# A change to a kernel

A Trainium2 kernel in Tile. Each change is traced through the code before it is run; then its result is given, and at the end why.

## The reference

~~~python
import math
import jax, jax.numpy as jnp
from jax import lax
import numpy as np
D_MODEL = 1024
BATCH = 1
SEQ = 1024
DEPTH = 1
D_BRANCH = D_MODEL
N_BRANCH = 3
CONV_K = 31
HGRN_HEAD = 128
HGRN_HEADS = D_BRANCH // HGRN_HEAD
HGRN_CHUNK = 64
FOX_HEAD = 64
FOX_HEADS = D_BRANCH // FOX_HEAD
Q_BLOCK = 128
EPS = 1e-6
SPLIT_SIZES = (D_BRANCH, D_BRANCH, D_BRANCH,
               D_BRANCH, D_BRANCH, D_BRANCH, D_BRANCH,
               D_BRANCH, D_BRANCH, D_BRANCH, D_BRANCH, FOX_HEADS,
               N_BRANCH * D_MODEL)
N_IN = sum(SPLIT_SIZES)
kernel_name = 'hybrid_conv_hgrn2_fox_gated'
def rms_norm(x, g):
    xf = x.astype(jnp.float32)
    y = xf * lax.rsqrt(jnp.mean(xf * xf, axis=-1, keepdims=True) + EPS)
    return (y * g.astype(jnp.float32)).astype(x.dtype)
def layer_norm(x, g, b):
    xf = x.astype(jnp.float32)
    mu = jnp.mean(xf, axis=-1, keepdims=True)
    var = jnp.mean(jnp.square(xf - mu), axis=-1, keepdims=True)
    y = (xf - mu) * lax.rsqrt(var + EPS)
    return (y * g.astype(jnp.float32) + b.astype(jnp.float32)).astype(x.dtype)
def conformer_conv(val, glu_gate, conv_w, conv_b, ln_g, ln_b):
    u = val * jax.nn.sigmoid(glu_gate)
    y = lax.conv_general_dilated(
        u, conv_w[:, None, :].astype(u.dtype), window_strides=(1,),
        padding=[(CONV_K - 1, 0)],
        dimension_numbers=('NWC', 'WIO', 'NWC'),
        feature_group_count=D_BRANCH) + conv_b
    return jax.nn.silu(layer_norm(y, ln_g, ln_b))
def hgrn2(q, f_pre, i, lb, norm_g):
    B, S, _ = q.shape
    H, Dh, C = HGRN_HEADS, HGRN_HEAD, HGRN_CHUNK
    nc = S // C
    f32 = jnp.float32
    qf = jax.nn.silu(q.astype(f32))
    z = f_pre.astype(f32)
    lbf = lb.astype(f32)
    f = lbf + (1.0 - lbf) * jax.nn.sigmoid(z)
    k = 1.0 - f
    log_f = jnp.logaddexp(jnp.log(lbf), jnp.log1p(-lbf) + jax.nn.log_sigmoid(z))
    v = i.astype(f32)
    def to_chunks(t):
        return t.reshape(B, nc, C, H, Dh).transpose(1, 0, 3, 2, 4)
    causal = jnp.tril(jnp.ones((C, C), dtype=bool))
    def step(state, xs):
        qc, kc, vc, gc = xs
        b = jnp.cumsum(gc, axis=2)
        diff = b[:, :, :, None, :] - b[:, :, None, :, :]
        decay = jnp.exp(jnp.where(causal[:, :, None], diff, -jnp.inf))
        scores = jnp.einsum('bhtd,bhsd,bhtsd->bhts', qc, kc, decay)
        o = (jnp.einsum('bhts,bhsv->bhtv', scores, vc)
             + jnp.einsum('bhtd,bhdv->bhtv', qc * jnp.exp(b), state))
        b_last = b[:, :, -1:, :]
        new_state = (jnp.exp(b_last[:, :, 0, :])[..., None] * state
                     + jnp.einsum('bhsd,bhsv->bhdv', kc * jnp.exp(b_last - b), vc))
        return new_state, o
    s0 = jnp.zeros((B, H, Dh, Dh), f32)
    _, o = lax.scan(step, s0, (to_chunks(qf), to_chunks(k), to_chunks(v), to_chunks(log_f)))
    o = o.transpose(1, 0, 3, 2, 4).reshape(B, S, H, Dh)
    o = o * lax.rsqrt(jnp.mean(o * o, axis=-1, keepdims=True) + EPS)
    o = o * norm_g.astype(f32).reshape(H, Dh)
    return o.reshape(B, S, D_BRANCH).astype(q.dtype)
def forgetting_attention(q, k, v, f_logit, qn_g, kn_g):
    B, S, _ = q.shape
    H, Dh = FOX_HEADS, FOX_HEAD
    f32 = jnp.float32
    qh = rms_norm(q.reshape(B, S, H, Dh), qn_g).transpose(0, 2, 1, 3)
    kh = rms_norm(k.reshape(B, S, H, Dh), kn_g).transpose(0, 2, 1, 3)
    vh = v.reshape(B, S, H, Dh).transpose(0, 2, 1, 3)
    F = jnp.cumsum(jax.nn.log_sigmoid(f_logit.astype(f32)), axis=1).transpose(0, 2, 1)
    nb = S // Q_BLOCK
    q_blocks = qh.reshape(B, H, nb, Q_BLOCK, Dh).transpose(2, 0, 1, 3, 4)
    F_blocks = F.reshape(B, H, nb, Q_BLOCK).transpose(2, 0, 1, 3)
    key_pos = jnp.arange(S)
    scale = 1.0 / math.sqrt(Dh)
    def block(args):
        qb, Fb, blk = args
        logits = jnp.einsum('bhqd,bhkd->bhqk', qb, kh).astype(f32) * scale
        logits = logits + Fb[..., None] - F[:, :, None, :]
        q_pos = blk * Q_BLOCK + jnp.arange(Q_BLOCK)
        logits = jnp.where(key_pos[None, :] <= q_pos[:, None], logits, -jnp.inf)
        p = jax.nn.softmax(logits, axis=-1).astype(vh.dtype)
        return jnp.einsum('bhqk,bhkd->bhqd', p, vh)
    out = lax.map(block, (q_blocks, F_blocks, jnp.arange(nb)))
    return out.transpose(1, 0, 3, 2, 4).reshape(B, S, D_BRANCH)
def setup_inputs(seed: int = 0) -> dict:
    key = jax.random.key(seed)
    ks = jax.random.split(key, 15)
    nrm = jax.random.normal
    return {
        'x': nrm(ks[0], (BATCH, SEQ, D_MODEL), jnp.float32),
        'norm_g': 1.0 + 0.02 * nrm(ks[1], (DEPTH, D_MODEL), jnp.float32),
        'w_in': nrm(ks[2], (DEPTH, D_MODEL, N_IN), jnp.float32) * D_MODEL ** -0.5,
        'conv_w': nrm(ks[3], (DEPTH, CONV_K, D_BRANCH), jnp.float32) * CONV_K ** -0.5,
        'conv_b': 0.02 * nrm(ks[4], (DEPTH, D_BRANCH), jnp.float32),
        'conv_ln_g': 1.0 + 0.02 * nrm(ks[5], (DEPTH, D_BRANCH), jnp.float32),
        'conv_ln_b': 0.02 * nrm(ks[6], (DEPTH, D_BRANCH), jnp.float32),
        'hgrn_lb_logits': 0.5 * nrm(ks[7], (DEPTH, D_BRANCH), jnp.float32),
        'hgrn_norm_g': 1.0 + 0.02 * nrm(ks[8], (DEPTH, D_BRANCH), jnp.float32),
        'fox_f_bias': 2.0 + 0.1 * nrm(ks[9], (DEPTH, FOX_HEADS), jnp.float32),
        'fox_qn_g': 1.0 + 0.02 * nrm(ks[10], (DEPTH, FOX_HEAD), jnp.float32),
        'fox_kn_g': 1.0 + 0.02 * nrm(ks[11], (DEPTH, FOX_HEAD), jnp.float32),
        'w_branch': nrm(ks[12], (DEPTH, N_BRANCH, D_BRANCH, D_MODEL), jnp.float32) * D_BRANCH ** -0.5,
        'w_out': nrm(ks[13], (DEPTH, D_MODEL, D_MODEL), jnp.float32) * (0.5 * D_MODEL ** -0.5),
    }
def reference(x, norm_g, w_in, conv_w, conv_b, conv_ln_g, conv_ln_b, hgrn_lb_logits,
              hgrn_norm_g, fox_f_bias, fox_qn_g, fox_kn_g, w_branch, w_out):
    B, S, _ = x.shape
    split_points = np.cumsum(SPLIT_SIZES)[:-1].tolist()
    p = jax.nn.softmax(hgrn_lb_logits.astype(jnp.float32), axis=0)
    cum = jnp.cumsum(p, axis=0)
    lower_bounds = cum - cum[0:1]
    for l in range(DEPTH):
        h = rms_norm(x, norm_g[l])
        proj = jnp.einsum('bsd,dn->bsn', h, w_in[l])
        (a_val, a_glu, a_gate, b_q, b_f, b_i, b_gate,
         c_q, c_k, c_v, c_gate, c_f, merge) = jnp.split(proj, split_points, axis=-1)
        ya = conformer_conv(a_val, a_glu, conv_w[l], conv_b[l], conv_ln_g[l], conv_ln_b[l]) * jax.nn.silu(a_gate)
        yb = hgrn2(b_q, b_f, b_i, lower_bounds[l], hgrn_norm_g[l]) * jax.nn.silu(b_gate)
        yc = forgetting_attention(c_q, c_k, c_v, c_f + fox_f_bias[l], fox_qn_g[l], fox_kn_g[l]) * jax.nn.silu(c_gate)
        branches = jnp.stack([ya, yb, yc], axis=2)
        branch_d = jnp.einsum('bskc,kcd->bskd', branches, w_branch[l])
        gates = jax.nn.sigmoid(merge.reshape(B, S, N_BRANCH, D_MODEL))
        mixed = jnp.sum(gates * branch_d, axis=2)
        x = x + jnp.einsum('bsd,de->bse', mixed, w_out[l])
    return x
_drawn_inputs = setup_inputs
def setup_inputs(seed=0):
    import zlib
    import numpy as np
    out = dict(_drawn_inputs(seed))
    spreads = {}
    factors = {'norm_g': 8.0,
     'conv_b': 32.439,
     'conv_ln_g': 48.739,
     'conv_ln_b': 48.325,
     'hgrn_norm_g': 37.629,
     'fox_f_bias': 8.0,
     'fox_qn_g': 8.0,
     'fox_kn_g': 8.0}
    for name, (base, spread) in spreads.items():
        noise = np.random.default_rng([zlib.crc32(name.encode()), seed]).standard_normal(out[name].shape)
        drawn = base * np.exp(spread * noise) if base else spread * noise
        out[name] = __import__('jax').numpy.asarray(drawn.astype(out[name].dtype))
    for name, factor in factors.items():
        out[name] = (out[name] * factor).astype(out[name].dtype)
    return out
~~~

## The kernel

This version passes the check below. Parts that the changes do not touch are left out, as marked.

~~~python
from contextlib import ExitStack
import concourse.bass as bass
import concourse.bass_isa as bass_isa
import concourse.tile as tile
from concourse import mybir
from concourse.masks import make_identity
F32 = mybir.dt.float32
F32R = mybir.dt.float32r
UI32 = mybir.dt.uint32
AF = mybir.ActivationFunctionType
ALU = mybir.AluOpType
PSUM = bass.MemoryType.PSUM
DRAM = bass.MemoryType.DRAM
AX = mybir.AxisListType.X
RMAX = bass_isa.ReduceOp.max
RADD = bass_isa.ReduceOp.add
P = 128
S = 1024
H2 = 512
KT = 8
EPS = 1e-6
NEG = -1e30
FW = 1056
NF1 = 10
NF2 = 8
RES = 5
HP = 300
NLB = 3
OGY = 3500.0
OGZ = 500.0
HGY = 300.0
ATY = 2500.0
OC = 1
OW = S - OC * P
OAT = 4
AHC = 3
ORD = "a0b1c"
AHB = 2
MASKNS = 400.0
ATTLAG = 0.0
NWARM = 16
class Free:
    def __init__(self):
        self.late, self.early, self.slot = [], [], {}
        self.count = 0
    def add(self, pool, n, name, early):
        (self.early if early else self.late).extend((pool, f"{name}{i}", early) for i in range(n))
    def n(self, late=False):
        return len(self.late) + (0 if late else len(self.early))
    def get(self, late=False, dt=F32):
        s = self.early.pop(0) if self.early and not late else self.late.pop(0)
        self.count += 1
        t = s[0].tile([P, FW], dt, name=f"{s[1]}_{self.count}", tag=s[1], bufs=1)
        self.slot[id(t)] = (s, t)
        return t
    def put(self, *ts):
        for t in ts:
            s = self.slot.pop(id(t))[0]
            (self.early if s[2] else self.late).append(s)
class Co:
    def __init__(self, gen, name):
        self.gen, self.name = gen, name
        self.last = 0.0
        self.ready = 0.0
        self.cond = None
        self.dve = False
class Sched:
    MARGIN = 1700.0
    def __init__(self, nc):
        self.nc = nc
        self.t = {"pe": 0.0, "act": 0.0, "dve": 0.0, "pool": 0.0}
        self.cos = []
        self.cur = None
        self.lin = None
        self.table = "-"
    def use(self, e, ns):
        c = self.cur
        s = max(self.t[e], c.last)
        self.t[e] = c.last = s + ns
    def mm(self, out, lhsT, rhs, start, stop, ns):
        if self.cur is self.lin:
            self.t["pe"] += ns
            self.cur.last = self.t["pe"]
        else:
            self.use("pe", ns)
        self.nc.tensor.matmul(out, lhsT=lhsT, rhs=rhs, start=start, stop=stop)
    def tr(self, out, in_, ident):
        self.use("pe", 110)
        self.nc.tensor.transpose(out, in_, ident)
    def act(self, out, in_, func, **kw):
        ns = 0.833 * in_.free_size() + 100 + 93 * (len(kw) > 0)
        want = {AF.Exp: "e", AF.Ln: "l", AF.Sigmoid: "s", AF.Tanh: "es"}.get(func)
        if want is not None and self.table not in want:
            self.table = want[0]
            ns += 1283
        self.use("act", ns)
        return self.nc.scalar.activation(out, in_, func, **kw)
    def tt(self, out, a, b, op):
        self.use("dve", 1.04 * out.free_size() + 65)
        self.nc.vector.tensor_tensor(out=out, in0=a, in1=b, op=op)
    def stt(self, out, a, s, b, op0, op1):
        self.use("dve", 1.04 * out.free_size() + 65)
        self.nc.vector.scalar_tensor_tensor(out=out, in0=a, scalar=s, in1=b, op0=op0, op1=op1)
    def ts(self, out, a, s1, s2, op0, op1):
        self.use("dve", 0.6 * out.free_size() + 65)
        self.nc.vector.tensor_scalar(out=out, in0=a, scalar1=s1, scalar2=s2, op0=op0, op1=op1)
    def cp(self, out, in_):
        self.use("dve", 0.6 * out.free_size() + 65)
        self.nc.vector.tensor_copy(out, in_)
    def pred(self, out, mask, data):
        self.use("dve", 1.04 * out.free_size() + 90)
        self.nc.vector.copy_predicated(out, mask, data)
    def start(self, gen, name, dve=False):
        c = Co(gen, name)
        c.dve = dve
        c.last = c.ready = self.cur.last if self.cur is not None else 0.0
        self.cos.append(c)
        return c
# ... lines 119 to 161 left out
def build(tc, x, norm_g, w_in, conv_w, conv_b, ln_g, ln_b, hgrn_g, f_bias, qn_g, kn_g,
# ... lines 163 to 171 left out
    const = ctx.enter_context(tc.tile_pool(name="const", bufs=1))
    wpool = ctx.enter_context(tc.tile_pool(name="wpool", bufs=2))
    f1pool = ctx.enter_context(tc.tile_pool(name="f1", bufs=1))
    psum = ctx.enter_context(tc.tile_pool(name="psum", bufs=2, space=PSUM))
    dram = ctx.enter_context(tc.tile_pool(name="dram", bufs=1, space=DRAM))
    hctx = ExitStack()
    hpool = hctx.enter_context(tc.tile_pool(name="hpool", bufs=1, side="right"))
    p1ctx, yctx = ExitStack(), ExitStack()
    banks = [psum.tile([P, H2], F32, name=f"bank{i}", bufs=1) for i in range(8)]
    lbanks, xbanks = banks[:NLB], banks[NLB:]
    def ps_lin():
        lbanks.append(lbanks.pop(0))
        return lbanks[-1]
    def bget(n):
        if len(xbanks) < n:
            yield lambda: len(xbanks) >= n
        return [xbanks.pop(0) for _ in range(n)]
    def bput(*ts):
        xbanks.extend(ts)
    ident = const.tile([P, P], F32, name="ident")
    make_identity(nc, ident)
    eps_t = const.tile([P, 1], F32, name="eps_t")
    nc.vector.memset(eps_t, EPS)
    warm = const.tile([P, 1], F32, name="warm")
    nc.scalar.activation(warm, eps_t, AF.Sqrt)
    eps4_t = const.tile([P, 1], F32, name="eps4_t")
    nc.vector.memset(eps4_t, 4 * EPS)
    one_t = const.tile([P, 1], F32, name="one_t")
    nc.vector.memset(one_t, 1.0)
    ones_bd = const.tile([P, P], F32R, name="ones_bd")
# ... lines 202 to 204 left out
    lvl = {m: const.tile([P, 192], F32, name=f"lvl{m}") for m in (2, 8)}
    lvl1 = const.tile([P, 64], F32, name="lvl1")
    vecs = const.tile([P, KT, 35], F32, name="vecs")
    taps = const.tile([P, KT, 31], F32, name="taps")
    lnh = const.tile([P, KT, 2], F32, name="lnh")
    ghalf = const.tile([P, KT, 1], F32, name="ghalf")
    gq = const.tile([P, 1], F32, name="gq")
    gk = const.tile([P, 1], F32, name="gk")
    fb = const.tile([16, 1], F32, name="fb")
    negF = const.tile([P, KT, 16], F32, name="negF")
    rk = const.tile([P, 2, KT, 2], F32, name="rk")
    sm = const.tile([P, 168], F32, name="sm")
    ss = const.tile([P, KT, 4], F32, name="ss")
    dgs = [const.tile([P, P], F32, name=f"dg{i}") for i in range(2)]
    for m in (2, 8):
        g = P // (4 * m)
        nc.gpsimd.memset(lvl[m], 1.0)
        lv = lvl[m].rearrange("p (g c) -> p g c", g=g)
        off = 0
        for j in range(3):
            w = (3 - j) * m
            v = lv[:, :, off:off + w]
            nc.gpsimd.affine_select(out=v, in_=v, pattern=[[-4 * m, g], [0, w]],
                                    compare_op=ALU.is_ge, fill=0.0, base=-j * m,
                                    channel_multiplier=1)
            nc.gpsimd.affine_select(out=v, in_=v, pattern=[[4 * m, g], [0, w]],
                                    compare_op=ALU.is_ge, fill=0.0, base=(j + 1) * m - 1,
                                    channel_multiplier=-1)
            off += w
    nc.gpsimd.memset(lvl1, 1.0)
    nc.gpsimd.affine_select(out=lvl1, in_=lvl1, pattern=[[-2, 64]], compare_op=ALU.is_equal,
                            fill=0.0, base=0, channel_multiplier=1)
    F = Free()
    F.add(f1pool, NF1, "fa", False)
    f2pool = p1ctx.enter_context(tc.tile_pool(name="f2", bufs=1))
    F.add(f2pool, NF2, "fb", True)
    Qst = [f2pool.tile([P, S], F32R, name=f"qst{h}") for h in range(2)]
    Khi = [f2pool.tile([P, S], F32R, name=f"khi{h}") for h in range(2)]
    Klo = [f2pool.tile([P, S], F32R, name=f"klo{h}") for h in range(2)]
    Gt = [f2pool.tile([P, 2 * KT, 96], F32, name=f"gt{h}") for h in range(2)]
    nc.vector.memset(Klo[0][64:128].bitcast(F32), 0.0)
    nc.vector.memset(Klo[1][0:64].bitcast(F32), 0.0)
    ydram = {b: dram.tile([KT, P, S], F32, name=f"y{b}") for b in "bc"}
    zdram = dram.tile([KT, P, S], F32, name="zdram")
    mdram = dram.tile([KT, P, S], F32, name="mdram")
    def need(n, late=False):
        return lambda: F.n(late) >= n
    def fput(*ts):
        F.put(*ts)
    class Job:
        def __init__(self, src, X, done, pre=None, narrow=False):
            self.src, self.X, self.done, self.pre, self.narrow = src, X, done, pre, narrow
            self.raw = self.hi = self.lo = None
    def fetch(j):
        j.raw = wpool.tile([P, KT, P], F32, name="wraw", tag="wraw", bufs=2)
        nc.sync.dma_start(out=j.raw, in_=j.src.rearrange("(k p) c -> p k c", p=P))
    def split(j, eng=nc.vector, pin=lambda ins: ins):
        j.hi = wpool.tile([P, KT, P], F32R, name="whi", tag="whi", bufs=2)
        if j.narrow:
            pin(nc.scalar.activation(j.hi, j.raw, AF.Copy))
            pin(eng.tensor_tensor(out=j.hi[:, :, 32:48], in0=j.raw[:, :, 0:16],
                                  in1=j.hi[:, :, 0:16].bitcast(F32), op=ALU.subtract))
            return
        j.lo = wpool.tile([P, KT, P], F32R, name="wlo", tag="wlo", bufs=2)
        with tc.high_priority(0 if sc.lin is None else HP):
            pin(nc.scalar.activation(j.hi, j.raw, AF.Copy))
            pin(eng.tensor_tensor(out=j.lo, in0=j.raw, in1=j.hi.bitcast(F32), op=ALU.subtract))
        sc.t["act"] += 950
        sc.t["dve"] += 1130
    def lin(jobs, hooks):
        seq = [(0, 0), (1, 0), (0, 1), (1, 1)] + [(n, h) for n in range(2, len(jobs)) for h in (0, 1)]
        for m, (n, half) in enumerate(seq):
# ... lines 277 to 280 left out
            for i in {0: (), 3: (2,)}.get(m, (n + 1,) if n > 1 and not half else ()):
                if i < len(jobs):
                    split(jobs[i])
            if not half and j.pre is not None:
                yield from j.pre()
            X = j.X()
# ... lines 287 to 302 left out
    def halves(a):
        if F.n() < 1:
            yield need(1)
        t = F.get(dt=F32R)
        hi, lo = t[:, 0:H2], t[:, H2:S]
        sc.act(hi, a, AF.Copy)
        sc.tt(lo, a, hi.bitcast(F32), ALU.subtract)
        return t, hi, lo
    def new_pair(c):
        return {"c": c}
    busy = {"K": False, "Q": False, "G": False}
    NEWTON = (-0.0625, 0.1875)
# ... lines 315 to 336 left out
    def fgate2():
        yield
        b = fg["F"]
        pt, = yield from bget(1)
        for k in range(KT):
            sc.tr(pt[:, k * 16:(k + 1) * 16], b[0:16, k * P:(k + 1) * P], ident[0:16, 0:16])
        sc.act(negF, pt[:, 0:128].rearrange("p (k h) -> p k h", k=KT), AF.Copy, scale=-1.0)
        fput(b)
        bput(pt)
    def q_pre(st):
        def f():
            yield need(2 + RES)
            st["qg"], st["sq"] = F.get(), F.get()
        return f
    def q_done(st):
        def f(half, hs, ps):
            sc.act(st["qg"][:, hs], ps, AF.Identity, scale=gq)
            sc.act(st["sq"][:, hs], ps, AF.Square)
        return f
    def k_pre(st):
        def f():
            yield lambda: F.n() >= 2 + RES and not busy["K"]
            busy["K"] = True
            st["sk"], st["y0"] = F.get(), F.get()
        return f
    def k_done(st):
        def f(half, hs, ps):
            for h in range(2):
                a = slice(h * 64, h * 64 + 64)
                b = slice(64 - h * 64, 128 - h * 64)
                sc.act(Khi[h][a, hs], ps[a, :], AF.Copy, scale=gk[a])
                sc.act(Khi[h][b, hs], ps[a, :], AF.Copy, scale=gk[a])
                sc.stt(Klo[h][a, hs], ps[a, :], gk[a], Khi[h][a, hs].bitcast(F32),
                       ALU.mult, ALU.subtract)
            sc.act(st["sk"][:, hs], ps, AF.Copy)
            if half == 1:
                sc.start(qkprep(st), f"qk{st['c']}")
# ... lines 374 to 430 left out
    def v_pre(st):
        def f():
            yield need(2 + RES)
            st["vT"], st["V"] = F.get(), F.get()
        return f
    def v_done(st, tag, cb):
        def f(half, hs, ps):
            sc.act(st["vT"][:, hs], ps, AF.Copy)
            if half == 1:
                sc.start(vprep(st, tag, cb), f"v{tag}{st['c']}")
        return f
# ... lines 442 to 456 left out
    def g_pre(st):
        def f():
            yield need(2 + RES)
            st["gt"], st["th"] = F.get(), F.get()
        return f
    def g_done(st):
        def f(half, hs, ps):
            sc.act(st["th"][:, hs], ps, AF.Tanh, scale=0.5)
            sc.stt(st["gt"][:, hs], st["th"][:, hs], 1.0, ps, ALU.add, ALU.mult)
            if half == 1:
                fput(st.pop("th"))
                st["g"] = True
        return f
    def att(st):
# ... lines 471 to 476 left out
        for i in (3, 2, 1, 0):
            yield need(i + 2)
            T = [F.get() for _ in range(i + 1)]
            MB = F.get()
# ... lines 481 to 507 left out
    def soft(st, i, T, MB, blks):
        c = st["c"]
        M = MB[:, 0:H2].rearrange("p (h t) -> p h t", h=2)
        B = MB[:, H2:S].rearrange("p (h t) -> p h t", h=2)
        V = st["V"]
        def fold(op):
            if i:
                sc.tt(M, blks[0], blks[1], op)
            else:
                sc.cp(M, blks[0])
            for j in range(2 if i else 1, 2 * i + 2):
                v = M if j < 2 * i + 1 else M[:, :, P:256]
                sc.tt(v, v, blks[j], op)
        dg = T[i][:, 0:768].rearrange("p (h t) -> p h t", h=2)
        for a in (0, 256):
            v = dg[:, :, a:a + P]
            sc.use("pool", MASKNS)
            nc.gpsimd.affine_select(out=v, in_=v, pattern=[[0, 2], [1, P]], compare_op=ALU.is_ge,
                                    fill=NEG, base=0, channel_multiplier=-1)
        fold(ALU.max)
        sc.use("pool", 3600)
        nc.gpsimd.partition_all_reduce(MB[:, H2:S], MB[:, 0:H2], P, RMAX)
        yield 0
        for k in range(i):
# ... lines 532 to 540 left out
        sc.use("pool", 3600)
        nc.gpsimd.partition_all_reduce(MB[:, H2:S], MB[:, 0:H2], P, RADD)
        sc.cur.last = mark
        ts_ = slice(256 * i, 256 * i + 256)
# ... lines 545 to 561 left out
        if st["left"] == 0:
            L, O = st["L"][:, 0:S], st["O"][:, 0:S]
# ... lines 564 to 569 left out
    def bq_pre(st):
        def f():
            yield lambda: F.n() >= 1 + RES and not busy["G"]
            busy["G"] = True
            st["sg"] = F.get()
        return f
    def bq_done(st):
        def f(half, hs, ps):
            sg = st["sg"][:, hs]
            sc.act(sg, ps, AF.Tanh, scale=0.5)
            sc.stt(Gt[0][:, half * 8:half * 8 + 8, 0:64], sg.rearrange("p (c t) -> p c t", c=8),
                   1.0, ps.rearrange("p (c t) -> p c t", c=8), ALU.add, ALU.mult)
            if half == 1:
                fput(st.pop("sg"))
        return f
    def bf_pre(st):
        def f():
            yield need(2 + RES)
            st["f"], st["k0"] = F.get(), F.get()
        return f
    def bf_done(st):
        def f(half, hs, ps):
            sc.act(st["f"][:, hs], ps, AF.Sigmoid)
            sc.act(st["k0"][:, hs], ps, AF.Sigmoid, scale=-1.0)
        return f
    def hgrn(st):
# ... lines 596 to 604 left out
        Sv = Ss[:, 0:S].rearrange("p (c t) -> p c t", c=KT)
        sc.nc.gpsimd.memset(Ss[:, 0:S], 0.0)
        sc.tt(G0[:, :, 64:96], q0[:, :, :, 1], f4[:, :, :, 1], ALU.mult)
        qa2 = qa[:, 0:S].rearrange("p (c g e) -> p c g e", c=2 * KT, e=2)
# ... lines 609 to 618 left out
        def half_levels(cp, kk, G):
            ps, = yield from bget(1)
            pv = ps[:, 0:384].rearrange("p (c x) -> p c x", c=4)
            for q in range(4):
                for r in range(2):
                    e = 8 * cp + 2 * q + r
                    sc.mm(pv[r * 64:(r + 1) * 64, q, :], kk[:, e * 64:(e + 1) * 64], G[:, e, :],
                          True, True, 150)
            return ps, pv
# ... lines 628 to 640 left out
        for li, (m, Tm, Um, Tn) in enumerate(((2, T2, U2, T8), (8, T8, U8, T32),
                                              (32, T32, U32, T128))):
            n = S // m
            G = n // 4
# ... lines 645 to 756 left out
        sc.use("pool", 7200)
        nc.gpsimd.partition_all_reduce(Ss[:, 0:S], KN[:, 0:S], P, RADD)
        sc.act(KN[:, 0:S], Ss[:, 0:S], AF.Ln, scale=1.0 / P, bias=eps4_t)
        sc.act(KN[:, 0:S], KN[:, 0:S], AF.Exp, scale=-0.5)
# ... lines 761 to 766 left out
    def glu_pre(st):
        def f():
            yield need(2, True)
            st["th"], st["u"] = F.get(True), F.get(True)
            nc.gpsimd.memset(st["u"][:, 0:30], 0.0)
        return f
    def glu_done(st):
        def f(half, hs, ps):
            sc.act(st["th"][:, hs], ps, AF.Tanh, scale=0.5)
        return f
    def val_done(st):
        def f(half, hs, ps):
            sc.stt(st["u"][:, 30 + half * H2:30 + (half + 1) * H2], st["th"][:, hs], 1.0, ps,
                   ALU.add, ALU.mult)
            if half == 1:
                fput(st.pop("th"))
                sc.start(conv(st), f"conv{st['c']}", dve=True)
        return f
# ... lines 785 to 804 left out
    def lnstats():
        yield need(3)
        mean, ssq, zt = cv["sum"], F.get(), [F.get(), F.get()]
        sc.use("pool", 7200)
        nc.gpsimd.partition_all_reduce(ssq[:, 0:S], mean[:, 0:S], P, RADD)
        sc.act(mean[:, 0:S], ssq[:, 0:S], AF.Copy, scale=1.0 / 1024)
        for c in range(KT):
# ... lines 812 to 825 left out
        sc.use("pool", 7200)
        nc.gpsimd.partition_all_reduce(var, w, P, RADD)
        sc.act(w, var, AF.Ln, scale=1.0 / 1024, bias=eps_t)
        sc.act(rs, w, AF.Exp, scale=-0.5)
# ... lines 830 to 836 left out
    Y = {}
    def yload(b):
        yield lambda: "pool" in Y and Y["free"]
        Y["free"] = False
        for k in range(KT):
# ... lines 842 to 845 left out
            sc.use("pool", 2300)
            nc.gpsimd.tensor_tensor(out=Y["lo"][k], in0=t[:, 0:S], in1=Y["hi"][k].bitcast(F32),
                                    op=ALU.subtract)
            fput(t)
# ... lines 850 to 852 left out
    def merge_pre(b, j):
        def f():
            yield need(1, True)
            mg[b, j] = F.get(True)
        return f
    def merge_done(b, j):
        def f(half, hs, ps):
            sc.act(mg[b, j][:, hs], ps, AF.Tanh, scale=0.5)
        return f
    def br_pre(b, j):
        def f():
# ... lines 864 to 867 left out
            if b == "a":
                yield lambda: cv.get("ya") == KT
                if "mix" not in Y:
                    hctx.close()
                    mp = ctx.enter_context(tc.tile_pool(name="mix", bufs=1, side="right"))
                    Y["mix"] = [[mp.tile([P, S], F32R, name=f"mx{n}{k}") for k in range(KT)]
                                for n in ("hi", "lo")]
            else:
                yield lambda: Y.get(b)
        return f
    def br_done(b, j):
        def f(half, hs, ps):
            th = mg[b, j][:, hs]
            sc.stt(th, th, 1.0, ps, ALU.add, ALU.mult)
            if b != "c":
                sc.tt(th, th, mg[b, j, "old"][:, hs], ALU.add)
            if b == "a":
                mh, ml = Y["mix"][0][j][:, hs], Y["mix"][1][j][:, hs]
                sc.act(mh, th, AF.Copy, scale=0.5)
                sc.stt(ml, th, 0.5, mh.bitcast(F32), ALU.mult, ALU.subtract)
            else:
                nc.sync.dma_start(out=mdram[j, :, hs], in_=th)
            if half == 1:
                if b != "c":
                    fput(mg[b, j, "old"])
                fput(mg[b, j])
                if j == KT - 1:
                    Y["free"] = True
                    if b == "a":
                        Y["end"] = True
                elif b == "a" and j == OAT:
                    sc.start(oprep(), "oprep")
        return f
    def yX():
        return [Y["hi"], Y["lo"]]
    def ag_pre(st):
        def f():
            yield lambda: cv.get("done") and Y["free"] and F.n() >= 4
            st["gt"], st["th"], st["z"], st["w"] = (F.get() for _ in range(4))
            nc.sync.dma_start(out=st["z"][:, 0:S], in_=zdram[st["c"]])
        return f
    def ag_done(st):
        def f(half, hs, ps):
            c = st["c"]
            th, gt = st["th"][:, hs], st["gt"][:, hs]
            sc.act(th, ps, AF.Tanh, scale=0.5)
            sc.stt(gt, th, 1.0, ps, ALU.add, ALU.mult)
            if half == 1:
                z, w = st["z"][:, 0:S], st["w"][:, 0:S]
                th, gt = st["th"][:, 0:S], st["gt"][:, 0:S]
                sc.tt(z, z, cv["rs"][:, 0:S], ALU.mult)
                sc.act(th, z, AF.Tanh, scale=lnh[:, c, 0:1], bias=lnh[:, c, 1:2])
                sc.ts(w, z, vecs[:, c, 32:33], vecs[:, c, 33:34], ALU.mult, ALU.add)
                sc.stt(w, th, 1.0, w, ALU.add, ALU.mult)
                sc.stt(w, w, 0.25, gt, ALU.mult, ALU.mult)
                sc.act(Y["hi"][c], w, AF.Copy)
                sc.tt(Y["lo"][c], w, Y["hi"][c].bitcast(F32), ALU.subtract)
                fput(*(st[n] for n in ("gt", "th", "z", "w")))
                cv["ya"] = c + 1
                if c == KT - 1:
                    fput(cv["rs"])
        return f
    def o_pre(st):
        def f():
            yield need(3)
            st["t"], st["x"], st["o"] = F.get(), F.get(), F.get()
            c = st["c"]
            nc.sync.dma_start(out=st["x"][:, 0:S].rearrange("p (i e) -> p i e", i=KT),
                              in_=x[:, c * P:(c + 1) * P].rearrange("(i p) e -> p i e", p=P))
        return f
    def o_done(st):
        def f(half, hs, ps):
            sc.act(st["t"][:, hs], ps, AF.Copy)
            sc.start(ofin(st, half, hs), f"o{st['c']}")
        return f
    def ofin(st, half, hs):
        yield
        c = st["c"]
        ps, = yield from bget(1)
        for q in range(4):
            k = half * 4 + q
            sc.tr(ps[:, q * P:(q + 1) * P], st["t"][:, k * P:(k + 1) * P], ident)
        sc.tt(st["o"][:, hs], ps, st["x"][:, hs], ALU.add)
        bput(ps)
        nc.sync.dma_start(
            out=out[half * H2:(half + 1) * H2, c * P:(c + 1) * P].rearrange("(i p) e -> p i e", p=P),
            in_=st["o"][:, hs].rearrange("p (i e) -> p i e", i=4))
        if half == 1:
            fput(st["t"], st["x"], st["o"])
    od = {}
    def oprep():
        raws = []
        for c in range(OC, KT):
            yield need(1)
            t = F.get()
            nc.sync.dma_start(out=t[:, 0:S].rearrange("p (k c) -> p k c", k=KT),
                              in_=w_out[:, c * P:(c + 1) * P].rearrange("(k p) c -> p k c", p=P))
            raws.append(t)
        yield lambda: Y.get("end")
        yctx.close()
        wp = ctx.enter_context(tc.tile_pool(name="wo", bufs=1))
        od["hi"], od["lo"] = (wp.tile([P, KT, OW], F32R, name=n) for n in ("wohi", "wolo"))
        for i, t in enumerate(raws):
            cs = slice(i * P, (i + 1) * P)
            v = t[:, 0:S].rearrange("p (k c) -> p k c", k=KT)
            sc.act(od["hi"][:, :, cs], v, AF.Copy)
            sc.tt(od["lo"][:, :, cs], v, od["hi"][:, :, cs].bitcast(F32), ALU.subtract)
            fput(t)
            yield 0
        od["ok"] = True
    def odirect():
        yield lambda: od.get("ok")
        mh, ml = Y["mix"]
        parts = [(o, min(H2, OW - o)) for o in range(0, OW, H2)]
        for i in range(KT):
            yield need(2)
            xt, ot = F.get(), F.get()
            ts_ = slice(i * P, (i + 1) * P)
            nc.sync.dma_start(out=xt[:, 0:OW], in_=x[ts_, OC * P:])
            pss = [ps_lin() for _ in parts]
            for k in range(KT):
                for a, b, first, last in ((mh, "hi", True, False), (mh, "lo", False, False),
                                          (ml, "hi", False, True)):
                    for ps, (o, n) in zip(pss, parts):
                        sc.mm(ps[:, 0:n], a[k][:, ts_], od[b][:, k, o:o + n], first and k == 0,
                              last and k == KT - 1, n * 0.42 + 3)
                if k in (3, 7):
                    yield 0
            for ps, (o, n) in zip(pss, parts):
                sc.tt(ot[:, o:o + n], ps[:, 0:n], xt[:, o:o + n], ALU.add)
            nc.sync.dma_start(out=out[ts_, OC * P:], in_=ot[:, 0:OW])
            fput(xt, ot)
    def col(o, c, w=P):
        return w_in[:, o * S + c * P:o * S + c * P + w]
    jobs = []
    jobs.append(Job(w_in[:, 11 * S:11 * S + P], hX, fgate_done, lambda: iter([need(3)]),
                    narrow=True))
    t128 = [const.tile([P, KT], F32, name=f"t128_{i}") for i in range(2)]
    for c in range(KT):
        sa, sb = new_pair(c), new_pair(c)
        sb["T128"] = t128[c % 2]
        jobs.append(Job(col(7, c), hX, q_done(sa), q_pre(sa)))
        jobs.append(Job(col(8, c), hX, k_done(sa), k_pre(sa)))
        jobs.append(Job(col(9, c), hX, v_done(sa, "c", (lambda s: lambda: sc.start(att(s), f"att{s['c']}"))(sa)), v_pre(sa)))
        jobs.append(Job(col(10, c), hX, g_done(sa), g_pre(sa)))
        jobs.append(Job(col(3, c), hX, bq_done(sb), bq_pre(sb)))
        jobs.append(Job(col(4, c), hX, bf_done(sb), bf_pre(sb)))
        jobs.append(Job(col(5, c), hX, v_done(sb, "b", (lambda s: lambda: sc.start(hgrn(s), f"hg{s['c']}"))(sb)), v_pre(sb)))
        jobs.append(Job(col(6, c), hX, g_done(sb), g_pre(sb)))
    def swap():
        yield lambda: prog["c"] == KT and prog["b"] == KT and len(F.early) == NF2
        F.early = []
        p1ctx.close()
        yp = yctx.enter_context(tc.tile_pool(name="yp", bufs=1))
        Y["hi"] = [yp.tile([P, S], F32R, name=f"yhi{k}") for k in range(KT)]
        Y["lo"] = [yp.tile([P, S], F32R, name=f"ylo{k}") for k in range(KT)]
        Y["pool"], Y["free"] = True, True
        sc.start(yload("c"), "yloadc")
    def conv_jobs(c):
        s = {"c": c}
        return [Job(col(1, c), hX, glu_done(s), glu_pre(s)), Job(col(0, c), hX, val_done(s))]
    def mcol(b, j):
        o = 11 * S + 16 + "abc".index(b) * S + j * P
        return w_in[:, o:o + P]
    def mjob(b, j):
        return Job(mcol(b, j), hX, merge_done(b, j), merge_pre(b, j))
    def bjob(b, j):
        i = "abc".index(b)
        return Job(w_branch[i][:, j * P:(j + 1) * P], yX, br_done(b, j), br_pre(b, j))
    for o in ORD:
        jobs += conv_jobs(int(o)) if o in "01" else [mjob("c", "abcd".index(o))]
    for j in range(KT):
        jobs.append(bjob("c", j))
        if j + 2 < KT:
            jobs += conv_jobs(j + 2)
        if j + AHC < KT:
            jobs.append(mjob("c", j + AHC))
    jobs += [mjob("b", j) for j in range(AHB)]
    for j in range(KT):
        jobs.append(bjob("b", j))
        if j + AHB < KT:
            jobs.append(mjob("b", j + AHB))
    for c in range(KT):
        s = {"c": c}
        jobs.append(Job(col(2, c), hX, ag_done(s), ag_pre(s)))
    jobs += [mjob("a", j) for j in range(KT)]
    jobs += [bjob("a", j) for j in range(KT)]
    for c in range(OC):
        s = {"c": c}
        jobs.append(Job(w_out[:, c * P:(c + 1) * P], lambda: Y["mix"], o_done(s), o_pre(s)))
    hT = [hpool.tile([P, KT, S], F32R, name=n) for n in ("hT_hi", "hT_lo")]
    xts = [F.get(True) for _ in range(KT)]
    gbc, vst = F.get(True), F.get(True)
    sq = F.get()
    xgs = [F.get() for _ in range(4)]
    xg = xgs + xts[4:]
    for i in range(KT):
        nc.sync.dma_start(out=xts[i][:, 0:S], in_=x[i * P:(i + 1) * P, :])
        if i == 0:
            nc.sync.dma_start(out=gbc[:, 0:S], in_=norm_g.broadcast_to([P, S]))
        if i in (3, 5):
            fetch(jobs[(i - 3) // 2])
    keep = tc.keep_in_program_order
    sbanks = banks[:7]
    for _ in range(NWARM):
        nc.tensor.matmul(banks[7][:, 0:P], lhsT=ident, rhs=ident, start=True, stop=True)
    pts = {}
    def col3(i):
        return [ss[:, i, n:n + 1] for n in range(3)]
    def x_sq(i, pin):
        pin(nc.scalar.activation(sq[:, 0:S], xts[i][:, 0:S], AF.Square, accum_out=ss[:, i, 0:1]))
    def x_sqrt(i, pin):
        v, r, _ = col3(i)
        pin(nc.vector.tensor_scalar(out=v, in0=v, scalar1=1.0 / S, scalar2=EPS, op0=ALU.mult,
                                    op1=ALU.add))
        pin(nc.scalar.activation(r, v, AF.Sqrt))
    def x_g(i, pin):
        e = nc.gpsimd if i % 2 else nc.vector
        pin(e.tensor_tensor(out=xg[i][:, 0:S], in0=xts[i][:, 0:S], in1=gbc[:, 0:S], op=ALU.mult))
    def x_newton(i, pin):
        v, r, e = col3(i)
        pin(nc.vector.reciprocal(r, r))
        pin(nc.vector.scalar_tensor_tensor(out=e, in0=r, scalar=v, in1=r, op0=ALU.mult,
                                           op1=ALU.mult))
        pin(nc.vector.tensor_scalar(out=e, in0=e, scalar1=-0.5, scalar2=1.5, op0=ALU.mult,
                                    op1=ALU.add))
    def x_dg(i, pin):
        v, r, e = col3(i)
        x_newton(i, pin)
        pin(nc.vector.tensor_scalar(out=dgs[i % 2], in0=ident, scalar1=r, scalar2=e,
                                    op0=ALU.mult, op1=ALU.mult))
    def x_rows(i, pin):
        v, r, e = col3(i)
        xt = xg[i][:, 0:S]
        x_newton(i, pin)
        if i % 2:
            pin(nc.vector.tensor_scalar(out=xt, in0=xt, scalar1=r, scalar2=e, op0=ALU.mult,
                                        op1=ALU.mult))
        else:
            pin(nc.vector.tensor_tensor(out=r, in0=r, in1=e, op=ALU.mult))
            pin(nc.vector.scalar_tensor_tensor(out=xt, in0=xts[i][:, 0:S], scalar=r,
                                               in1=gbc[:, 0:S], op0=ALU.mult, op1=ALU.mult))
    def x_mm(i, pin):
        for hb in range(2):
            sbanks.append(sbanks.pop(0))
            pt = pts[i, hb] = sbanks[-1]
            for q in range(4):
                kk = hb * 4 + q
                o, a = pt[:, q * P:(q + 1) * P], xg[i][:, kk * P:(kk + 1) * P]
                if i < 4:
                    pin(nc.tensor.matmul(o, lhsT=a, rhs=dgs[i % 2], start=True, stop=True))
                else:
                    pin(nc.tensor.transpose(o, a, ident))
    def x_out(i, hb, pin):
        dst = [h[:, hb * 4:hb * 4 + 4, i * P:(i + 1) * P] for h in hT]
        pv = pts[i, hb].rearrange("p (a b) -> p a b", a=4)
        pin(nc.scalar.activation(dst[0], pv, AF.Copy))
        pin(nc.vector.tensor_tensor(out=dst[1], in0=pv, in1=dst[0].bitcast(F32), op=ALU.subtract))
    K = keep
    x_sq(0, K), x_sqrt(0, K), x_g(0, K), x_dg(0, K), x_mm(0, K)
    x_sq(1, K), x_sqrt(1, K), x_g(1, K), x_dg(1, K), x_mm(1, K)
    x_sq(2, K), x_sqrt(2, K), x_g(2, K), x_dg(2, K), x_mm(2, K)
    x_sq(3, K), x_sqrt(3, K), x_g(3, K), x_dg(3, K), x_out(0, 0, K), x_mm(3, K)
    x_out(0, 1, K), split(jobs[0], nc.gpsimd, K)
    for i in (1, 2, 3):
        x_out(i, 0, K), x_out(i, 1, K)
    def free(ins):
        return ins
    def x_two(i):
        for n in (i, i + 1):
            x_sq(n, K)
            if n % 2:
                x_g(n, K)
            x_sqrt(n, K), x_rows(n, K)
        if i == 4:
            split(jobs[1], nc.gpsimd, K)
    def x_two_out(i):
        sbanks[:] = xbanks[:4]
        for n in (i, i + 1):
            x_mm(n, free)
            for hb in range(2):
                x_out(n, hb, free)
        if i == 6:
            fput(gbc, sq, *xts[4:])
    x_two(4)
    x_two(6)
    nc.sync.dma_start(out=vst[0:31, 0:S], in_=conv_w[0])
    for r, a in ((31, conv_b), (32, ln_g), (33, ln_b), (34, hgrn_g)):
        nc.sync.dma_start(out=vst[r:r + 1, 0:S], in_=a)
    for h in range(2):
        for dst, a in ((gq, qn_g), (gk, kn_g)):
            nc.sync.dma_start(out=dst[h * 64:(h + 1) * 64, :], in_=a[0].unsqueeze(1))
    nc.sync.dma_start(out=fb, in_=f_bias[0].unsqueeze(1))
    pt = xbanks[0]
    for k in range(KT):
        nc.tensor.transpose(pt[:, k * 35:(k + 1) * 35], vst[0:35, k * P:(k + 1) * P],
                            ident[0:35, 0:35])
    nc.vector.tensor_copy(vecs, pt[:, 0:KT * 35].rearrange("p (k r) -> p k r", k=KT))
    nc.vector.tensor_scalar(out=taps, in0=vecs[:, :, 0:31], scalar1=0.5, scalar2=None,
                            op0=ALU.mult)
    nc.vector.tensor_scalar(out=lnh, in0=vecs[:, :, 32:34], scalar1=0.5, scalar2=None,
                            op0=ALU.mult)
    nc.vector.tensor_scalar(out=ghalf, in0=vecs[:, :, 34:35], scalar1=0.5, scalar2=None,
                            op0=ALU.mult)
    fput(vst, *xgs, *xts[0:4])
    sc.start(swap(), "swap")
    def yb():
        yield lambda: Y.get("c") and Y["free"]
        sc.start(yload("b"), "yloadb")
    sc.start(yb(), "yb")
    sc.run(lin(jobs, {0: lambda: x_two_out(4), 1: lambda: x_two_out(6)}))
    ctx.close()
    return sc
_INS = ["x", "norm_g", "w_in", "conv_w", "conv_b", "conv_ln_g", "conv_ln_b", "hgrn_norm_g",
        "fox_f_bias", "fox_qn_g", "fox_kn_g", "w_branch", "w_out"]
_OUTS = [((1, 1024, 1024), "float32")]
def kernel(**inputs):
    import numpy as _np
    import concourse.bacc as _bacc
    import concourse.tile as _tile
    from concourse import mybir as _mybir
    from concourse.bass_utils import run_bass_kernel_spmd as _run
    nc = _bacc.Bacc("TRN2", target_bir_lowering=False, num_devices=1)
    arrays, args = {}, []
    for name in _INS:
        a = _np.ascontiguousarray(inputs[name])
        arrays[f"in_{name}_dram"] = a
        args.append(nc.dram_tensor(f"in_{name}_dram", a.shape, _mybir.dt.from_np(a.dtype), kind="ExternalInput").ap())
    for i, (shape, dtype) in enumerate(_OUTS):
        dt = _mybir.dt.from_np(_np.dtype(dtype))
        args.append(nc.dram_tensor(f"out_{i}_dram", shape, dt, kind="ExternalOutput").ap())
    with _tile.TileContext(nc, schedule_with_timeline_sim=True) as tc:
        build(tc, *args)
    r = _run(nc, [arrays], core_ids=[0])
    got = tuple(r.results[0][f"out_{i}_dram"] for i in range(len(_OUTS)))
    return got[0]
~~~

## The check

Each version is built for the chip and then run in the instruction-level simulator with its race detector on. The run must end, and the outputs must be finite and agree with the reference within bounds. A version can fail by a data race, a semaphore race, a deadlock, NaN or inf, wrong values, a read of memory that it has not written, or a refusal by the build. The simulator fills memory that was never written with NaN and refuses most reads of bytes that still belong to an earlier tile. Tile gives a tile its slot at its first write; tiles of one tag take their slots in the order in which the code first writes them, while other ready work may be reordered; a deadlock over slots is found when the kernel is built.

## Change 1, to the kernel above

~~~diff
--- before.py
+++ after.py
@@ -1068,7 +1068,7 @@
         if i in (3, 5):
             fetch(jobs[(i - 3) // 2])
     keep = tc.keep_in_program_order
-    sbanks = banks[:7]
+    sbanks = list(banks)
     for _ in range(NWARM):
         nc.tensor.matmul(banks[7][:, 0:P], lhsT=ident, rhs=ident, start=True, stop=True)
     pts = {}
@@ -1127,18 +1127,15 @@
     x_sq(0, K), x_sqrt(0, K), x_g(0, K), x_dg(0, K), x_mm(0, K)
     x_sq(1, K), x_sqrt(1, K), x_g(1, K), x_dg(1, K), x_mm(1, K)
     x_sq(2, K), x_sqrt(2, K), x_g(2, K), x_dg(2, K), x_mm(2, K)
-    x_sq(3, K), x_sqrt(3, K), x_g(3, K), x_dg(3, K), x_out(0, 0, K), x_mm(3, K)
-    x_out(0, 1, K), split(jobs[0], nc.gpsimd, K)
-    for i in (1, 2, 3):
-        x_out(i, 0, K), x_out(i, 1, K)
+    x_sq(3, K), x_sqrt(3, K), x_g(3, K), x_dg(3, K), x_mm(3, K)
+    x_out(0, 0, K), x_out(1, 0, K), split(jobs[0], nc.gpsimd, K)
+    for i, hb in ((2, 0), (3, 0), (0, 1), (1, 1), (2, 1), (3, 1)):
+        x_out(i, hb, K)
     def free(ins):
         return ins
     def x_two(i):
-        for n in (i, i + 1):
-            x_sq(n, K)
-            if n % 2:
-                x_g(n, K)
-            x_sqrt(n, K), x_rows(n, K)
+        x_sq(i, K), x_sqrt(i, K), x_sq(i + 1, K), x_g(i + 1, K), x_sqrt(i + 1, K)
+        x_rows(i, K), x_rows(i + 1, K)
         if i == 4:
             split(jobs[1], nc.gpsimd, K)
     def x_two_out(i):
~~~

### Trace

1. The hunks, in order.
 - Hunk 1: `sbanks = banks[:7]` becomes `sbanks = list(banks)`. The rotation used by `x_mm` grows from PSUM banks 0..6 to banks 0..7.
 - Hunk 2, first part: `x_out(0, 0, K)` moves from before `x_mm(3, K)` to after it. `split(jobs[0], nc.gpsimd, K)` now follows `x_out(1, 0, K)`. The other six `x_out` calls run as (2,0), (3,0), (0,1), (1,1), (2,1), (3,1).
 - Hunk 2, second part: `x_two(i)` loses its loop. Its order is now sq(i), sqrt(i), sq(i+1), g(i+1), sqrt(i+1), rows(i), rows(i+1). It touches `sq`, `ss`, `xts[4..7]` (also named `xg[4..7]`) and `gbc`.
 - No tile, tag, shape, pool or semaphore is added.

2. List aliasing. `x_mm` does `sbanks.append(sbanks.pop(0))`, and `x_two_out` does `sbanks[:] = xbanks[:4]`. Would these change `banks`, `lbanks` or `xbanks`? `list(banks)` makes a new list, and `lbanks, xbanks = banks[:NLB], banks[NLB:]` made two more earlier. The rotation leaves all three others alone. `banks[7]` in the warm loop is still the eighth tile.

3. Banks by hand. `x_mm(0)` pops bank 0, appends it and takes `sbanks[-1]` = bank 0, then bank 1 for hb=1. `x_mm(1)` takes 2 and 3, `x_mm(2)` takes 4 and 5, `x_mm(3)` takes 6 and 7. Eight halves land in eight distinct banks. In the old list of seven, the last half, (3,1), came back to bank 0, so `x_out(0, 0, K)` had to be traced before `x_mm(3, K)`. Is a bank overwritten now before `x_out` reads it? (0,0) sits in bank 0, (3,1) in bank 7, and nothing writes a bank a second time before `x_out(3, 1)`. Moving the read of bank 0 behind `x_mm(3)` therefore loses nothing, since `pts[i, hb]` holds the tile of each half.

4. Bank 7 has an earlier writer: `nc.tensor.matmul(banks[7][:, 0:P], lhsT=ident, rhs=ident, start=True, stop=True)`, sixteen times and not pinned. Could one land after `x_mm(3)` hb=1, q=0, which writes the same columns 0:128? Both are writes to one tile. The warm ones are traced first, so a write-after-write dependency holds them ahead on the same engine. The Trainium skill's TensorE page says MATMULs start and complete in program order, so the later data stands. Accumulation: every matmul of `x_mm` has `start=True, stop=True`. The four q writes of a bank go to disjoint 128-column ranges, and none adds to another, so a cleared `has_written` bit harms nothing. 4*128 fp32 = 2048 bytes, exactly one bank.

5. Later users of the banks. `pt = xbanks[0]` is bank 3 (`banks[3]`), written by eight transposes for `vecs`. Its earlier content (1,1) is read by `x_out(1, 1, K)`, traced before. `x_two_out` takes `xbanks[:4]`, and `ps_lin` takes banks 0..2, first bank 0. All are traced after the eight `x_out` calls, so each gets a write-after-read edge. Bank 7 is `xbanks[4]` at the start, and a `bget` that reaches it comes after `x_out(3, 1)`, which drained it. How `lin` calls the hooks is left out, but its relation to these banks follows trace order, and the hooks themselves are unchanged.

6. PE writes bank 7 while ScalarE and VectorE drain bank 0: different banks, which do not collide. Inside one half, `x_out` issues an ACT read of `pv` and a DVE read of the same `pv`. The DVE one also reads `dst[0]`, the ACT output, so it waits for the ACT instruction and the two reads do not overlap.

7. `dgs`. `x_dg(2)` rewrites `dgs[0]` after `x_mm(0)` read it, and `x_dg(3)` rewrites `dgs[1]` after `x_mm(1)`. Can the moved calls invert this? Trace order is still dg(0), mm(0), dg(1), mm(1), dg(2), mm(2), dg(3), mm(3), so `rhs=dgs[i % 2]` reads its own diagonal.

8. Pinned order as a source of deadlock. On PE: mm(0..3). On ACT: sq(3), sqrt(3), out(0,0), out(1,0), the copy to `j.hi`, out(2,0), and so on. On DVE: newton(3), dg(3), out(0,0), out(1,0), out(2,0). On GpSimd: g(1), g(3), then the narrow subtract. Could a pinned instruction await one placed later on its own engine? Each reads only values produced earlier in the traced order: out(0,0) needs mm(0), mm(3) needs dg(3), dg(3) needs sqrt(3). No bank or `dgs` slot needs a later drain, so every edge points backward in the trace and no cycle forms.

9. `split(jobs[0], ...)`. Its raw tile comes from `fetch(jobs[0])` at loop i=3, and `jobs[1]` is fetched at i=5. `narrow` is true for job 0: ACT writes all of `j.hi` (128 columns), then GpSimd writes 32:48 from raw 0:16 and hi 0:16, all in SBUF. The first write of tag `whi` for job 0 still comes before job 1's, which occurs in `x_two(4)`; two `whi` buffers hold both. The DMA filling `raw` depends on none of the moved calls.

10. Coverage of `hT`. The executed pairs are (0,0), (1,0), (2,0), (3,0), (0,1), (1,1), (2,1), (3,1): all eight, once each. Each writes `h[:, hb*4:hb*4+4, i*P:(i+1)*P]` in hi and lo, hence k 0..7 by columns 0:512. A first half of `lin` over columns 0:512 meets only written bytes.

11. `x_two(4)` by hand. `xg = xgs + xts[4:]`, so `xg[4]` is `xts[4]` and `xg[5]` is `xts[5]`, both modified in place. `x_sq(4)` reads raw `xts[4]`; `x_sqrt(4)` gives v and r. `x_sq(5)` reads raw `xts[5]`; only then does `x_g(5)` multiply `xts[5]` by `gbc` on GpSimd. Had `x_g(5)` come first, the mean square would contain the gain; it does not, and the engine crossing is a tracked write-after-read. `x_rows(4)` takes the even branch: newton, r*e, then `xts[4]` by r and `gbc`. No earlier `x_g(4)` ran, so the gain enters once. `x_rows(5)` takes the odd branch with r and e only, after `x_g(5)`. `x_two(6)` repeats this with 6 and 7.

12. Statistics. `col3(4)` and `col3(5)` name `ss[:, 4, 0:3]` and `ss[:, 5, 0:3]`, which are separate, so sqrt(5) before rows(4) overwrites nothing that newton(4) reads. The scratch `sq[:, 0:S]` is written by successive ACT squares and read by nobody. r is written by `AF.Sqrt` before `reciprocal` in both rows; e is written before use. Operands and dtypes are those of the same helper bodies, and no GpSimd instruction names PSUM.

13. Release times. `fput(vst, *xgs, *xts[0:4])` comes after `x_mm(3)`, the last reader of `xgs[3]`. `fput(gbc, sq, *xts[4:])` stays in `x_two_out(6)`, after `x_mm(6)` and `x_mm(7)`. No slot is given back early by the reorder.

14. Weighing. The riskiest new access is `x_mm(3)` writing bank 7 over the warm matmuls. The line `o, a = pt[:, q * P:(q + 1) * P], xg[i][:, kk * P:(kk + 1) * P]`, used with `start=True`, closes it: same engine, same tile, traced later, full overwrite. The other candidate, the gain applied before the square, is closed by `x_sq(i + 1, K), x_g(i + 1, K)`. The forecast is that the version meets no fault and passes, with a small remainder for how the builder schedules the pinned order.

Verdict before the run: it passes the check (chance of passing: 95 in 100).

### Result

The version passed the check.

## Why change 1 passed

A near version gave wrong values:

~~~text
output 0 (1, 1024, 1024): relative error 4.592e-01 (under 2e-2 is asked for); farthest at (0, 78, 225): -261.9353332519531 for 342.3074951171875
~~~

From that version to this one:

~~~diff
--- before.py
+++ after.py
@@ -1069,5 +1069,5 @@
             fetch(jobs[(i - 3) // 2])
     keep = tc.keep_in_program_order
-    sbanks = banks[:7]
+    sbanks = list(banks)
     for _ in range(NWARM):
         nc.tensor.matmul(banks[7][:, 0:P], lhsT=ident, rhs=ident, start=True, stop=True)
~~~

The easiest place to break was the read of bank 0. The change traces `x_out(0, 0, K)` after `x_mm(3, K)`, and `pts[0, 0]` holds bank 0. With `sbanks = list(banks)` the rotation gives banks 0,1 / 2,3 / 4,5 / 6,7 to the four calls, so no half is overwritten before its drain (the warm matmuls write bank 7 earlier, and nothing reads what they leave).

The near version has the same order with `sbanks = banks[:7]`. There the fourth call takes bank 6 and then bank 0 again. All four matmuls of half (3,1) overwrite the 512 columns of half (0,0), which nobody has read yet. `x_out(0, 0, K)` then copies block 3's features 512:1024 into `hT` as features 0:512 of tokens 0:128. Tile orders the accesses as they are traced, so this is well-ordered but wrong: no race, finite values. The message fits: relative error 4.592e-01, farthest at token 78, which lies in block 0.

The kernel before the change also had seven banks. It was protected by `x_out(0, 0, K), x_mm(3, K)`, which drained bank 0 before its reuse. The deciding rule comes from the code: a half must be drained, in traced order, before the rotation returns to its bank.

On a chip. No chip run of this version is shown, and a pass in the simulator leaves that open.

The trace in hindsight. The forecast was right. Step 3 decided it: it counts eight halves in eight banks and names the return of (3,1) to bank 0 under the old list, which is what the near version's run shows. Step 14 ranks the warm matmuls on bank 7 as the riskiest access; the near run points to the order of the drain and the bank count of step 3 instead. Steps 5 and 10 lean on `lin`, which is partly left out, for the later use of the banks and of `hT`. The pass settles, for the simulator, the pinned-order doubt of step 8 and the reordered `x_two` of step 11.

To carry over. When a drain is moved behind further writes into a rotating list of PSUM banks, count the halves written before the first drain against the length of the list. Tile keeps the traced order of conflicting accesses to one tile, so a bank reused too early, as in the near version, gives finite wrong values and no race.
